# A change to a kernel

A Trainium2 kernel in raw Bass. Each change is traced through the code before it is run; then its result is given, and at the end why.

## The inputs

From the reference program:

~~~python
D_MODEL = 1024
BATCH = 1
SEQ = 512
DEPTH = 1
EPS = 1e-6
CHUNK = 128
SSD_INNER = D_MODEL
SSD_HEADDIM = 64
SSD_HEADS = SSD_INNER // SSD_HEADDIM
SSD_GROUPS = 2
SSD_STATE = 128
SSD_CONV = 4
SSD_CONV_DIM = SSD_INNER + 2 * SSD_GROUPS * SSD_STATE
LRU_WIDTH = D_MODEL
LRU_BLOCKS = 4
LRU_BLOCK = LRU_WIDTH // LRU_BLOCKS
LRU_CONV = 4
LRU_C = 8.0
RET_HEADS = 4
RET_QK_DIM = D_MODEL // (2 * RET_HEADS)
RET_V_DIM = D_MODEL // RET_HEADS
RET_WIDTH = RET_HEADS * RET_V_DIM
ROPE_BASE = 10000.0
FFN_DIM = 3 * D_MODEL
FFN_CONV = 3
N_BRANCHES = 3
IN_SPLITS = (SSD_INNER, SSD_CONV_DIM, SSD_HEADS, LRU_WIDTH, LRU_WIDTH,
             RET_HEADS * RET_QK_DIM, RET_HEADS * RET_QK_DIM, RET_WIDTH, RET_WIDTH,
             N_BRANCHES * D_MODEL)
IN_PROJ_DIM = sum(IN_SPLITS)
DEPTH_2 = 2
N_A_LAYERS = DEPTH_2 // 2
N_B_LAYERS = DEPTH_2 - N_A_LAYERS
D_FF = 2816
FFN_HALF = 0.5
MEM_TOKENS = 256
MEM_HEADS = 4
MEM_HEAD_DIM = 64
MEM_WIDTH = MEM_HEADS * MEM_HEAD_DIM
def setup_inputs(seed=0):
    out = dict(first_inputs(seed))
    for name, value in second_inputs(seed + 1).items():
        if name != "x":
            out[name + "_2"] = value
    return out
def setup_inputs(seed=0):
    import zlib
    import numpy as np
    out = dict(_drawn_inputs(seed))
    spreads = {}
    factors = {'ssd_conv_b': 2.708,
     'ssd_norm': 3.94,
     'lru_b_a': 8.0,
     'lru_b_i': 8.0,
     'norm_ffn': 2.726,
     'ffn_conv_b': 3.8,
     'mem_norm_g_2': 8.0,
     'g_mem_q_2': 8.0,
     'g_mem_k_2': 8.0,
     'g_q_lora_2': 8.0,
     'g_q_nope_2': 8.0,
     'g_q_rope_2': 8.0,
     'kv_norm_g_2': 8.0,
     'g_ckv_2': 8.0,
     'g_k_nope_2': 8.0,
     'g_k_rope_2': 8.0}
    for name, (base, spread) in spreads.items():
        noise = np.random.default_rng([zlib.crc32(name.encode()), seed]).standard_normal(out[name].shape)
        drawn = base * np.exp(spread * noise) if base else spread * noise
        out[name] = __import__('jax').numpy.asarray(drawn.astype(out[name].dtype))
    for name, factor in factors.items():
        out[name] = (out[name] * factor).astype(out[name].dtype)
    return out
~~~

## The kernel

This version passes the check below. Parts that the changes do not touch are left out, as marked.

~~~python
from contextlib import ExitStack
import numpy as np
import concourse.bass as bass
from concourse import mybir
F32 = mybir.dt.float32
F32R = mybir.dt.float32r
I32 = mybir.dt.int32
ALU = mybir.AluOpType
ACT = mybir.ActivationFunctionType
AX = mybir.AxisListType
P = 128
S = 512
D = 1024
DT = D // P
CH = S // P
EPS = 1e-6
KB = 8
# ... lines 18 to 23 stand in the diff
RET_HEADS, RET_DK = 4, 128
F1 = 24
F2 = 22
MEM, MEM_HEADS, MEM_D = 256, 4, 64
MLA_HEADS, QK_DIM = 6, 192
# ... lines 29 to 54 left out
ST, PANELS = schedule()
POOL_RUNS = {"first": (ST["xbc"].n, ST["br0"].n),
# ... lines 57 to 70 left out
def split_count(n):
    return sum(split_by_pool(m) == split_by_pool(n) for m in range(n + 1))
def split_runs():
    edges = sorted({0, PANELS, *(a for a, _ in POOL_RUNS.values()), *(b + 1 for _, b in POOL_RUNS.values())})
    return [(a, b - 1) for a, b in zip(edges, edges[1:])]
# ... lines 76 to 82 stand in the diff
                ("cq", 3, 3 * P, S, (0, 1, 2, 3))]
class SmallNorm:
# ... lines 85 to 111 left out
def at(c, i, step):
    return c if i is None else i * step + c
# ... lines 114 to 119 left out
class Attention:
    def __init__(self, sems, heads, chunks, u0, t0, width, scale, pairs, probs, p_tok, scores, turned, outs, lag, stat,
# ... lines 122 to 124 left out
        self.heads, self.chunks, self.u0, self.t0, self.width, self.scale = heads, chunks, u0, t0, width, scale
# ... lines 126 to 134 left out
    def columns(self, u, which, e=None):
# ... lines 136 to 143 left out
        self.pairs, self.chunks, self.u0, self.t0, self.keys, self.scale = pairs, chunks, u0, t0, keys, scale
# ... lines 145 to 158 left out
    def columns(self, k, side, which, e=None):
# ... lines 160 to 165 left out
        self.sem, self.n, self.reg = sem, 0, None
# ... lines 167 to 176 left out
def build(nc, A, out):
    with ExitStack() as ctx:
        def sb(stack, name, shape, dt=F32):
            return stack.enter_context(nc.sbuf_tensor(name, shape, dt))
        def sem(name):
            return ctx.enter_context(nc.semaphore(name))
        raw = sb(ctx, "raw", [P, RAW, KB * P])
        w_hi = sb(ctx, "w_hi", [P, HL, KB * P], F32R)
        w_lo = sb(ctx, "w_lo", [P, HL, KB * P], F32R)
# ... lines 186 to 188 left out
        stage = sb(ctx, "stage", [P, 2, S])
        tmp = sb(ctx, "tmp", [P, 4, S])
        cpad = sb(ctx, "cpad", [P, 2, S + 4])
        acc = sb(ctx, "acc", [P, S])
# ... lines 193 to 198 left out
        with ExitStack() as one:
# ... lines 200 to 227 left out
                    scores = sb(r3, "ret_scores", [P, 2, CAUSAL])
                    rope_r = sb(r3, "rope_r", [P, 2, S])
# ... lines 230 to 237 stand in the diff
            ident_r = sb(one, "ident_r", [P, P], F32R)
            small = sb(one, "small", [P, 164])
# ... lines 240 to 242 left out
        with ExitStack() as two:
# ... lines 244 to 248 left out
            with ExitStack() as m:
                probs = sb(m, "probs", [P, 4, S])
                p_tok = sb(m, "p_tok", [P, 2, CH, S])
                qm = sb(m, "qm", [P, 2, S])
# ... lines 253 to 261 left out
                with ExitStack() as a:
# ... lines 263 to 266 left out
                    q_nope = sb(a, "q_nope", [P, MLA_HEADS, S])
                    k_nope = sb(a, "k_nope", [P, MLA_HEADS, S])
                    v_mla = sb(a, "v_mla", [P, CH, MLA_HEADS * P])
                    with ExitStack() as b:
                        mem_x1 = sb(b, "mem_x1", [P, DT, MEM])
                    with ExitStack() as b:
                        q_rope = sb(b, "q_rope", [P, MLA_HEADS // 2, S])
# ... lines 274 to 279 left out
        u_hi, u_lo = br_hi, br_lo
        half_rate, neg_rate, half_bias = small[:, 0:8], small[:, 64:72], (small[:, 48:56], small[:, 56:64])
        acs = acc[0:SSD_HEADS]
# ... lines 283 to 289 left out
        mem1_hi, mem1_lo = by_token(h_hi[:, 4:8]), by_token(h_lo[:, 4:8])
        mem_k1, mem_v1 = (spare[:, j].rearrange("p (a n) -> p a n", n=MEM) for j in range(2))
        mem_k1_whole = spare[:, 0]
# ... lines 293 to 296 left out
        class Joined:
            def __init__(self, first, last):
                self.first, self.last = first, last
            def __getitem__(self, at):
                return self.first[:, at[1]] if at[1] < H2 else self.last[:, at[1] - H2]
# ... lines 302 to 312 stand in the diff
        out_stored = sem("out_stored")
        consts_ready = sem("consts_ready")
        hi_ready = sem("hi_ready")
        lo_ready = sem("lo_ready")
        lo_by_pool = sem("lo_by_pool")
        panel_done = sem("panel_done")
        drained = sem("drained")
        posted = sem("posted")
        conv_done = sem("conv_done")
        dve_step = sem("dve_step")
# ... lines 323 to 326 left out
        h_ready = sem("h_ready")
# ... lines 328 to 338 left out
        acs_ready = sem("acs_ready")
        bcast_done = sem("bcast_done")
# ... lines 341 to 356 left out
        sin_in = sem("sin_in")
# ... lines 358 to 384 left out
        TURNED, OUTS = (AUX + 1, AUX + 2), (AUX + 3, AUX)
# ... lines 386 to 396 left out
        IDENT, ONES = mat["ident"], mat["ones"]
        eps_col = small[:, 160:161]
        whole = [(5, 0), (6, 0), (7, 0), (6, WIDTH[1])]
        def bank(t):
            return ps[:, t % BANKS]
        def lru_bank(b, m):
            return ps[:, AUX + m] if m < 4 else ps[:, (2 * b + m) % BANKS]
        def spread_bank(hd):
            return ps[:, AUX + hd % 2] if hd >= 2 else bank(ST["ssd_y"].t + 2 + hd)
        def vcol(name, c, i=None, step=0):
            return col(vec, VCOL[name] + c, i, step)
# ... lines 408 to 433 left out
        def lo_of(n):
            return lo_by_pool if split_by_pool(n) else lo_ready
        block = ctx.enter_context(nc.Block())
        @block.sync
        def _(sp):
# ... lines 439 to 446 stand in the diff
            sp.dma_start(vec[:, DT:], A["vec"][:, DT:]).then_inc(const_loaded, 16)
            for n in range(2, RAW):
                sp.dma_start(raw[:, n], wst[n]).then_inc(w_loaded[n], 16)
            def load(n, i=None):
                sp.wait_ge(lo_of(n), at(split_count(n), i, RAW))
                src = wst[n + RAW] if i is None else wst[bass.ds(i * RAW + (n + RAW), 1)].rearrange("a p n -> (a p) n")
                sp.dma_start(raw[:, n % RAW], src).then_inc(w_loaded[n % RAW], 16)
            for first, last in split_runs():
                last = min(last, PANELS - RAW - 1)
                rounds = (last - first + 1) // RAW
                if rounds > 1:
                    with sp.Fori(0, rounds) as i:
                        for n in range(first, first + RAW):
                            load(n, i)
# ... lines 461 to 466 stand in the diff
                first, last = POOL_RUNS[run]
                whole = (last - first + 1) // RAW
                def one(n, i=None):
                    pool.wait_ge(hi_ready, at(n + 1, i, RAW))
                    nc.gpsimd.tensor_tensor(w_lo[:, n % HL], raw[:, n % RAW], w_hi[:, n % HL].bitcast(F32), ALU.subtract)\
# ... lines 472 to 478 left out
            pool.wait_ge(posted, ST["br0"].s + 8)
            pool.dma_start(rope_r[:], A["rope_r"]).then_inc(side_loaded, 16)
            pool.wait_ge(side_loaded, 16)
            pool.dma_start(tmp[:], A["ret_decay"]).then_inc(side_loaded, 16)
            pool.wait_ge(side_loaded, 32)
            for c in range(DT):
                pool.wait_ge(posted, ST["br2"].s + c + 1)
                k = c // 2 + RET_HEADS * (c % 2)
                pool.dma_start(x_in[:, k], A["x"][:, k]).then_inc(x_again[k], 16)
            pool.wait_ge(posted, ST["s0a_out"].s + 8)
            pool.dma_start(mem_x[:], A["mem"]).then_inc(side_loaded, 16)
            pool.wait_ge(side_loaded, 48)
            split_run("conv")
            split_run("s1a")
            pool.wait_ge(posted, ST["s1a_out"].s + 8)
            pool.dma_start(mem_x1[:], A["mem"]).then_inc(side_loaded, 16)
            pool.wait_ge(side_loaded, 64)
# ... lines 496 to 506 stand in the diff
            norms = [0]
            hs = [0]
            late = [0]
            def three(dst, hi_w, lo_w, hi_x, lo_x, first, last):
# ... lines 511 to 513 left out
            def blocks(n, k):
                sl = slice(k * P, (k + 1) * P)
                return w_hi[:, n % HL, sl], w_lo[:, n % HL, sl]
            def bank_free(t, i=None, step=0):
                if t >= BANKS:
# ... lines 519 to 525 stand in the diff
                end = order[-1] if order else ktiles - 1
# ... lines 527 to 532 stand in the diff
                        pe.wait_ge(more[0], more[1](k))
                    mm = three(bank(t)[:, 0:cols], *blocks(n, k - part * KB), hi[:, k], lo[:, k],
                               k == 0, k == end)
                mm.then_inc(panel_done, 1)
            def gemm(name, hi, lo, ready=None, ktiles=KB, groups=None, after_first=None, more=None,
                     between=None, order=None):
                st, parts = ST[name], -(-ktiles // KB)
# ... lines 540 to 555 left out
            def norm_sum(ready, value, cols=S, tiles=DT):
# ... lines 557 to 559 left out
                nc.tensor.matmul(ps[:, AUX, 0:cols], ONES, acc[:, 0:cols], start=True, stop=True).then_inc(ss_done, 1)
                norms[0] += 1
                hs[0] += tiles
            def late_sum(two=False):
                late[0] += DT
                norm_sum(tile_squared, late[0], tiles=0)
                if two:
                    nc.tensor.matmul(ps[:, AUX + 1], ONES, spare[:, 0], start=True, stop=True).then_inc(ss_done, 1)
# ... lines 568 to 604 left out
            def normalised(name):
                pe.wait_ge(aux_used, spread_at[name])
# ... lines 607 to 609 left out
            def round_sums(r):
                dst, heads = aux_tile(), len(ROUNDS[r])
                ones = ONES[:, 0:32] if by_head(r) else mat["ones64"][:, 48:80]
                pe.wait_ge(act_squared, DT + heads * r + heads)
                for j in range(heads):
                    mm = nc.tensor.matmul(dst[32 * j:32 * j + 32, :], ones, square_slot[square_of(r, j)], start=True, stop=True)
                mm.then_inc(aux_done, 1)
                sum_at[r] = aux[0]
            def round_spread(r):
                pe.wait_ge(aux_used, sum_at[r])
                dst = [aux_tile() for _ in ROUNDS[r]]
                wide = P if by_head(r) else 64
                for first in range(0, P, wide):
                    for j in range(len(ROUNDS[r])):
                        rows, one = slice(32 * j, 32 * j + 32), 32 * j + first // 4
                        mm = nc.tensor.matmul(dst[j][first:first + wide, :], IDENT[rows, one:one + 1].to_broadcast([32, wide]),
                                              rows_rstd[r % 2][rows], start=True, stop=True)
                        if first + wide == P:
                            mm.then_inc(aux_done, 1)
                spread_at[r] = aux[0]
# ... lines 630 to 639 left out
            def att_value(a, value, hd):
                tile, first, last = a.tile(hd)
# ... lines 642 to 712 left out
            pe.wait_ge(acs_ready, 1)
# ... lines 714 to 729 left out
            def xs_turned(first, last):
                for j in range(first, last):
                    dst = aux_tile()
                    for c in range(CH):
                        mm = nc.tensor.transpose(dst[:, P * c:P * c + P], xbc[:, j, P * c:P * c + P], IDENT)
                    mm.then_inc(aux_done, 1)
# ... lines 736 to 745 stand in the diff
                if p == 0:
                    pe.wait_ge(grown_done, 2)
# ... lines 748 to 764 left out
            def y_carried(p):
                g = p // 4
                pe.wait_ge(state_taken, (CH - 1) * (g + 1))
                if p >= 5:
                    pe.wait_ge(posted, st.s + p - 1)
                elif p:
                    pe.wait_ge(posted, st.s + p)
# ... lines 772 to 777 left out
            pe.wait_ge(acs_ready, 2)
# ... lines 779 to 930 left out
            last = mem_att.n - 1
# ... lines 932 to 953 left out
            for g in range(3):
# ... lines 955 to 961 left out
                mm.then_inc(panel_done, 1)
# ... lines 963 to 968 left out
            def turn(tile):
                nc.tensor.matmul(aux_tile(), mat["half_turn"], tile, start=True, stop=True).then_inc(aux_done, 1)
            def v_turned_tiles(first):
                for hd in range(first, first + 2):
                    t = st.t + V_TILE[hd]
                    bank_free(t)
                    pe.wait_ge(drained, ST["ukv"].t + 2 * hd + 2)
# ... lines 976 to 978 left out
            def mem1_gemm(j):
                tile_part(st.n + MEM1_PANEL[j], st.t + MEM1_TILE[j], mem1_hi, mem1_lo, 0, 1, KB, ready=(h_ready, h_tile),
                          cols=MEM)
            def uq_gemm(g):
                n = st.n + UQ_PANEL[g]
                pe.wait_ge(lo_of(n), split_count(n))
                pe.wait_ge(lat_ready, 2)
                for m in range(min(2, 9 - 2 * g)):
                    t = st.t + UQ_TILE[2 * g + m]
                    bank_free(t)
                    for k in range(3):
                        mm = three(bank(t), *blocks(n, 3 * m + k), cq_hi[:, k], cq_lo[:, k], k == 0, k == 2)
                mm.then_inc(panel_done, 1)
            hs[0] += DT
            v_turned_tiles(0)
            uq_gemm(0)
            round_spread(0)
            round_sums(1)
            v_turned_tiles(2)
            uq_gemm(1)
# ... lines 999 to 1023 stand in the diff
                    for side in range(2):
                        mm = nc.tensor.matmul(dst[side][:, MEM * e:MEM * e + MEM],
                                              qm[half(side), j, mem_pairs.queries(k, e, 1)], mem_k1[half(side), j],
# ... lines 1027 to 1081 left out
                                              skip_group_check=c > 0)
                    mm.then_inc(mla_pairs.pv_done, 1)
            def pair_values(at_step):
# ... lines 1085 to 1098 stand in the diff
                    pe.wait_ge(aux_used, last_norms)
                if at_step + 2 < len(STEPS):
                    pair_scores(at_step + 2)
                if at_step:
                    pair_values(at_step - 1)
# ... lines 1104 to 1109 left out
        def _(act):
            norms, aux = [0], [0]
            def split(n, i=None, step=0):
                if n >= PANELS:
                    return
                r = n % RAW
                act.wait_ge(w_loaded[r], at(16 * (n // RAW + 1), i, 4 * step))
                if n >= HL:
                    act.wait_ge(panel_done, at(n - HL + 1, i, step))
                nc.scalar.activation(w_hi[:, n % HL], raw[:, r], ACT.Copy).then_inc(hi_ready, 1)
            def drain(n, t, dst, i=None, step=0, tstep=0, func=ACT.Copy, rows=slice(0, P), cols=S, bias=0.0, scale=1.0, src=None):
                act.wait_ge(panel_done, at(n + 1, i, step))
                src = bank(t) if src is None else src
                nc.scalar.activation(dst, src[rows, 0:cols], func, bias=bias, scale=scale).then_inc(drained, 1)
            def stage_slot(s, i=None, step=0):
                if s >= 2:
                    act.wait_ge(posted, at(s - 1, i, step))
                return stage[:, s % 2]
            def gemm(name, dst, func=ACT.Copy, parts=1, groups=None):
                st = ST[name]
                def body(i, o):
                    for b in range(4):
# ... lines 1132 to 1138 stand in the diff
                    body(None, o)
            def to_stage(name):
                return lambda c, i: stage_slot(ST[name].s + c, i, 4)
            def to_pad(name):
                def room(c, i):
                    cv = CV[name] + c
                    if cv >= 2:
                        act.wait_ge(conv_done, at(cv - 1, i, 4))
# ... lines 1147 to 1153 left out
            def round_squares(r, *tiles):
                for j, tile in enumerate(tiles):
                    nc.scalar.activation(square_slot[square_of(r, j)], tile, ACT.Square).then_inc(act_squared, 1)
            def round_root(r):
                aux[0] += 1
                act.wait_ge(aux_done, aux[0])
                nc.scalar.activation(rows_rstd[r % 2], ps[0:96, AUX + (aux[0] - 1) % 4], ACT.Sqrt, bias=eps_col[0:96],
                                     scale=1.0 / (P if by_head(r) else 64)).then_inc(rows_rooted, 1)
            def roots(*names):
                for name in names:
# ... lines 1164 to 1166 left out
                    nc.scalar.activation(small[:, n.stats], ps[:, AUX + (aux[0] - 1) % 4, 0:n.stats.stop - n.stats.start],
                                         ACT.Sqrt, bias=eps_col, scale=1.0 / n.dim).then_inc(small_rms, 1)
            def memory_root(r):
                aux[0] += 1
                act.wait_ge(aux_done, aux[0])
                nc.scalar.activation(r[:, 0:MEM], ps[:, AUX + (aux[0] - 1) % 4, 0:MEM], ACT.Sqrt, bias=eps_col,
                                     scale=1.0 / D).then_inc(mem_rms, 1)
            def att_copy(a, u):
# ... lines 1175 to 1177 left out
                nc.scalar.activation(a.p_tok[:, hd % 2, 0:w // P, q:q + P * a.chunks],
                                     src.rearrange("p (c n) -> p c n", n=P * a.chunks), ACT.Copy).then_inc(a.pt_copied, 1)
            def att_unit(a, u):
# ... lines 1181 to 1189 left out
                if u >= a.lag:
                    att_copy(a, u - a.lag)
# ... lines 1192 to 1203 stand in the diff
            nc.scalar.activation(small[0:16, 8:9], vcol("ssd_a_log", 0)[0:16], ACT.Exp).then_inc(sp_exp, 1)
            act.wait_ge(sp_in, 1)
# ... lines 1206 to 1209 left out
            for j in range(DT):
# ... lines 1211 to 1213 left out
                nc.scalar.activation(xb_hi[:, j], xb[:, j], ACT.Copy).then_inc(xb_cast, 1)
# ... lines 1215 to 1218 left out
                if j:
                    drain(st.n + j - 1, st.t + j - 1, sg[:, j - 1], func=ACT.Sigmoid)
            drain(st.n + DT - 1, st.t + DT - 1, sg[:, DT - 1], func=ACT.Sigmoid)
# ... lines 1222 to 1225 left out
            for b in range(LRU_BLOCKS):
                n, t = st.n + 3 * b, st.t + 6 * b
                split(n + 2)
                for m in range(2):
                    j = 2 * b + m
                    if b:
                        act.wait_ge(posted, st.s + 2 * b - 1 + m)
                    for g in range(2):
                        drain(n, t + 2 * m + g, tmp[:, m + 2 * g], func=ACT.Tanh, bias=half_bias[g][:, j:j + 1], scale=0.5,
                              src=lru_bank(b, 2 * m + g))
                    act.wait_ge(drained, t + 2 * m + 1)
                    nc.scalar.activation((acc, rstd)[m][:], tmp[:, m], ACT.Exp, bias=neg_rate[:, j:j + 1],
                                         scale=neg_rate[:, j:j + 1])
                    nc.scalar.activation(tmp[:, m], tmp[:, m], ACT.Tanh, bias=half_rate[:, j:j + 1],
                                         scale=half_rate[:, j:j + 1]).then_inc(lru_gate, 1)
# ... lines 1241 to 1451 left out
            for g in range(3):
# ... lines 1453 to 1458 left out
                for m in range(4):
                    hd = 2 * g + m // 2
                    drain(st.n + g, st.t + 4 * g + m, (q_nope if m % 2 else k_nope)[:, hd])
# ... lines 1462 to 1468 left out
            def v_copies(first):
                for hd in range(first, first + 2):
                    act.wait_ge(v_turned, hd + 1)
                    nc.scalar.activation(v_mla[:, :, P * hd:P * hd + P],
                                         bank(st.t + V_TILE[hd]).rearrange("p (c n) -> p c n", n=P), ACT.Copy)\
                        .then_inc(drained, 1)
            def uq_drain(g):
# ... lines 1476 to 1482 stand in the diff
                drain(n, st.t + MEM1_TILE[j], mem_k1[:, j] if j < 2 else mem_vt1[:, j - 2], cols=MEM)
            def drained_up_to(tile):
                act.wait_ge(drained, st.t + tile + 1)
            round_root(0)
            aux[0] += 3
# ... lines 1488 to 1520 stand in the diff
                w = a.width(k)
                for side in range(2):
                    act.wait_ge(a.pt_done, a.count(k, side))
                    src = ps[:, TURNED[side]][:, 0:a.chunks * w]
# ... lines 1525 to 1545 left out
        def _(dve):
# ... lines 1547 to 1549 left out
            def done(ins):
                steps.up(ins)
                dve.wait_ge(dve_step, steps.value())
            def split(n, i=None, step=0):
                if n >= PANELS or split_by_pool(n):
                    return
                dve.wait_ge(hi_ready, at(n + 1, i, step))
                v.tensor_tensor(w_lo[:, n % HL], raw[:, n % RAW], w_hi[:, n % HL].bitcast(F32), ALU.subtract)\
                    .then_inc(lo_ready, 1)
            def halves(hi, lo, src, sem=None):
                done(v.tensor_copy(hi, src))
                ins = v.tensor_tensor(lo, src, hi.bitcast(F32), ALU.subtract)
                if sem is None:
                    done(ins)
                else:
                    ins.then_inc(sem, 1)
            def drained_tile(t, i=None, step=0):
                dve.wait_ge(drained, at(t + 1, i, step))
            def x_gemm(name, post, nsteps, parts=1, groups=None):
                st = ST[name]
                split(st.n + 1)
                def body(i, o):
                    for b in range(4):
# ... lines 1573 to 1579 stand in the diff
                for o in groups or ():
                    body(None, o)
            def gemm(name, post, nsteps, parts=1, groups=None, before=None):
                st = ST[name]
                def body(i, o):
                    for b in range(4):
                        for part in range(parts):
                            split(st.n + (4 * o + b) * parts + part + 1, i, 4 * parts)
                        if post:
                            drained_tile(st.t + 4 * o + b, i, 4)
# ... lines 1590 to 1610 left out
            def scaled(n, t, dst, i=None, step=0, scale=rstd[:]):
                dve.wait_ge(panel_done, at(n + 1, i, step))
                v.tensor_tensor(dst, bank(t), scale, ALU.mult).then_inc(drained, 1)
            def times_gain(hi, lo, src, gain, sem):
                done(v.tensor_scalar(hi, src, gain, None, ALU.mult))
                v.scalar_tensor_tensor(out=lo, in0=src, scalar=gain, in1=hi.bitcast(F32), op0=ALU.mult, op1=ALU.subtract)\
                    .then_inc(sem, 1)
# ... lines 1618 to 1681 left out
            def att_unit(a, u):
# ... lines 1683 to 1693 left out
                for hd in a.due(u, 1):
                    tile, _, last = a.tile(hd)
                    if last:
                        att_out(a, tile)
# ... lines 1698 to 1704 stand in the diff
                    if old:
                        old(c, i)
                    ins = v.scalar_tensor_tensor(out=xt, in0=src, scalar=scale, in1=xt if base is None else base[:, c],
                                                 op0=ALU.mult, op1=ALU.add)
                    if gain is None:
                        ins.then_inc(posted, 1)
                        return
                    done(ins)
                    times_gain(pick(to[0], c, i, 4), pick(to[1], c, i, 4), xt, gain(c, i), posted)
                    square_sum(xt, tile_squared)
# ... lines 1715 to 1725 stand in the diff
            v.tensor_copy(ident_r[:], mat["ident"])
            v.tensor_copy(neg_r[:], mat["neg_lower"]).then_inc(consts_ready, 1)
# ... lines 1728 to 1740 left out
            drained_to = [acc[:], cpad[:, 0, 4:], cpad[:, 1, 4:], stage[:, 0], stage[:, 1], spare[:, 0], spare[:, 1], tmp[:, 0]]
# ... lines 1742 to 1752 left out
            def lru_low(c):
                dve.wait_ge(xb_cast, c + 1)
                v.tensor_tensor(xb_lo[:, c], xb[:, c], xb_hi[:, c].bitcast(F32), ALU.subtract).then_inc(conv_done, 1)
            def mix_tile(k):
                normalise(x, lambda k: vcol("norm_mix", k), h_hi, h_lo, (k,))
            for c in range(DT):
                scaled(st.n + c, st.t + c, drained_to[c])
# ... lines 1760 to 1826 left out
            ins.then_inc(acs_ready, 1)
            def br1_tiles(first, last):
                st = ST["br1"]
                for c in range(first, last):
                    split(st.n + c + 1)
                    drained_tile(st.t + c)
                    v.tensor_tensor(x[:, c], sg[:, c], stage[:, (st.s + c) % 2], ALU.mult).then_inc(posted, 1)
# ... lines 1834 to 1837 left out
            for g in range(SSD_GROUPS):
                src = aux_tile()
                v.tensor_tensor(cb[:, g].rearrange("p (c n) -> p c n", n=P), src.rearrange("p (c n) -> p c n", n=P),
                                mat["upper"].unsqueeze(1).to_broadcast([P, CH, P]), ALU.mult).then_inc(aux_used, 1)
# ... lines 1842 to 1851 left out
            v.tensor_tensor(tail, whole_chunk, acs_tok, ALU.subtract).then_inc(aux_used, 1)
            br1_tiles(6, 8)
            st = ST["ssd_y"]
            for j in range(DT):
                src = aux_tile()
                for c in range(CH):
                    ins = v.tensor_tensor(by_head(xs_tok[:, c, P * j:P * j + P]), by_head(src[:, P * c:P * c + P]),
# ... lines 1859 to 1865 stand in the diff
                    dve.wait_ge(tail_done, 1)
                for c in range(CH - 1):
# ... lines 1868 to 1870 left out
            def carry(g, c, b):
# ... lines 1872 to 1878 left out
                v.tensor_tensor(states[c][g], states[c][g], ps[:, b], ALU.add).then_inc(state_taken, 1)
            def pair_in(p):
# ... lines 1881 to 1884 left out
                drained_tile(st.t + (2 + 2 * p if p < DT - 2 else DT + p))
                done(v.scalar_tensor_tensor(out=y, in0=y, scalar=vcol("ssd_d", p), in1=stage[:, (st.s + p) % 2],
                                            op0=ALU.mult, op1=ALU.add))
                v.tensor_tensor(y[:, P:S], y[:, P:S], late, ALU.add).then_inc(posted, 1)
# ... lines 1889 to 2033 left out
            def unnormed(c, i):
                xt, z, final, gain = pick(x, c, i, 4), tmp[:, 2], vcol("norm_final", c, i, 4), gain2(0, 0)(c, i)
# ... lines 2036 to 2082 left out
            def memory_input(l, mem, r, hi, lo, tiles):
                for k in tiles:
                    h = acc[:, MEM * (k % 2):MEM * (k % 2) + MEM]
                    done(v.scalar_tensor_tensor(out=h, in0=mem[:, k], scalar=vcol("mem_norm_g_2", 8 * l + k),
                                                in1=r[:, 0:MEM], op0=ALU.mult, op1=ALU.mult))
                    halves(hi[:, k], lo[:, k], h, h_ready)
# ... lines 2089 to 2092 left out
            def memory_gain(which, l):
                return [vcol(f"g_mem_{which}_2", l)]
# ... lines 2095 to 2177 left out
            for k in range(2):
                halves(lat_hi[:, k], lat_lo[:, k], ckv[:, k], lat_ready if k else None)
            scaled(st.n + 2, st.t + 2, cq[:, 2])
# ... lines 2181 to 2188 stand in the diff
            c3 = 2 * np.pi - c1 - c2
            done(v.tensor_copy(angle, rope2[:, 0].bitcast(I32)))
            done(v.tensor_scalar(angle, angle, vcol("inv_freq", 0), None, ALU.mult))
            def rotary_table(k, quarter):
# ... lines 2193 to 2197 left out
                done(v.tensor_scalar(part, part, quarter * 2 * np.pi, 3.1415925, ALU.add, ALU.min))
                ins = v.tensor_scalar(rope2[:, k], part, -3.1415925, None, ALU.max)
                if k:
                    ins.then_inc(sin_in, 1)
# ... lines 2202 to 2220 stand in the diff
                done(v.tensor_tensor(tile, tile, rope2[:, 0], ALU.mult))
                v.tensor_tensor(tile, tile, turned, ALU.add).then_inc(aux_used, 1)
            def round_reciprocal(r):
                aux[0] += 1
                dve.wait_ge(rows_rooted, r + 1)
                v.reciprocal(rows_rstd[r % 2], rows_rstd[r % 2]).then_inc(aux_used, 1)
            def round_norms(gain, *tiles):
                for tile in tiles:
                    v.scalar_tensor_tensor(out=tile, in0=tile, scalar=gain, in1=aux_tile(), op0=ALU.mult, op1=ALU.mult)\
# ... lines 2230 to 2252 stand in the diff
                dve.wait_ge(a.scored, a.count(k, side))
                done(v.tensor_reduce(small[:, a.columns(k, side, 3)], score_bank(at_step, side)[:, 0:a.chunks * w].rearrange(
                    "p (e n) -> p e n", n=w), AX.X, ALU.max))
                v.tensor_scalar(small[:, a.columns(k, side, 0)], small[:, a.columns(k, side, 3)], -a.scale, None,
# ... lines 2257 to 2266 left out
            def pair_outs(at_step):
                a, k = STEPS[at_step]
                for tile in out_tiles(a, k) if a.ends_pair(k) else ():
                    dve.wait_ge(a.pv_done, a.t0 + tile + 1)
                    hi, lo = a.cat(tile)
# ... lines 2272 to 2284 stand in the diff
            clear_acc()
            x_gemm("wo1", residual(1.0, "wo1", gain2(1, 2), to=(h2_hi, h2_lo)), 3, groups=(0, 1))
            ffn("s1b", None, cut=H2 // 2)
def panels_of(w, ktiles=KB):
    k, n = w.shape
    parts = -(-ktiles // KB)
# ... lines 2291 to 2302 left out
def weight_stream(I):
# ... lines 2304 to 2306 left out
    part, o = {}, 0
    for name, n in names:
        part[name], o = w[:, o:o + n], o + n
# ... lines 2310 to 2324 left out
    n = CONV_T * P
    gb, gc, xt, qm = (panels_of(cw[:, a:b]) for a, b in ((0, n), (n, 2 * n), (2 * n, 3 * n), (3 * n, 3 * n + 256)))
# ... lines 2327 to 2333 stand in the diff
        half2 = F2 * P
        return [interleave(panels_of(w13[:, :half2]), panels_of(w13[:, half2:])), panels_of(w2, F2)]
# ... lines 2336 to 2345 left out
    uq = [blocks_of([blk(uq, k, c) for c in range(2 * g, min(2 * g + 2, 9)) for k in range(3)]) for g in range(5)]
# ... lines 2347 to 2350 left out
def tables():
# ... lines 2352 to 2367 left out
    return np.ascontiguousarray(np.stack(mats, 1)), rope, ret.astype(f), np.tile(freq, 4)
def kernel(**inputs):
    from concourse import bacc
    from concourse.bass_utils import run_bass_kernel_spmd
    I = {k: np.asarray(a) for k, a in inputs.items()}
# ... lines 2373 to 2376 left out
        I[name] = np.concatenate([I[name].reshape(-1), np.zeros(P - SSD_HEADS, np.float32)])
    for name in ("g_mem_q_2", "g_mem_k_2", "g_q_rope_2", "g_k_rope_2"):
        I[name] = np.repeat(I[name].reshape(-1, 1, 64), 2, 1)
# ... lines 2380 to 2387 left out
    A = {k: nc.dram_tensor("in_" + k, a.shape, mybir.dt.from_np(a.dtype), kind="ExternalInput").ap() for k, a in arrays.items()}
# ... lines 2389 to 2392 left out
~~~

## The check

Each version is built for the chip and then run in the instruction-level simulator with its race detector on. The run must end, and the outputs must be finite and agree with the reference within bounds. A version can fail by a data race, a semaphore race, a deadlock, NaN or inf, wrong values, a read of memory that it has not written, or a refusal by the build. The simulator fills memory that was never written with NaN and refuses most reads of bytes that still belong to an earlier tile. The race detector takes semaphore waits and drains, with what follows from them, as order. Queue order serves between TensorE's matmuls and transposes, except in the row-tile case below; on another engine it does not order a compute instruction's write after an earlier compute instruction's read, whatever the distance. It also counts as data races, when nothing orders them, two engines on one PSUM bank and 32-partition quadrant, reads included; two matmuls from different row tiles of one tiling mode into one bank and quadrant; and two Pool instructions in which different Q7 cores both read or both write the same 16 partitions, the cores being counted from each operand's start partition. A wait on an engine's compute instruction covers its earlier compute instructions. Most reads of SBUF or PSUM bytes last written under another tensor's name are refused, padding included.

## Change 1, to the kernel above

~~~diff
--- before.py
+++ after.py
@@ -18,6 +18,7 @@
 RAW, HL = 4, 2
 BANKS = 4
 AUX = 4
+HEAD = KB * P // 2
 SSD_HEADS, SSD_P, SSD_GROUPS = 16, 64, 2
 XBC = 12
 LRU_BLOCKS, LRU_C = 4, 8.0
@@ -76,7 +77,7 @@
 MEM1_PANEL, MEM1_TILE = (2, 3, 7, 8), (10, 11, 17, 18)
 UQ_PANEL, UQ_TILE = (0, 1, 4, 5, 6), (2, 3, 6, 7, 12, 13, 14, 15, 16)
 V_TILE = (0, 1, 4, 5, 8, 9)
-ROUNDS = [["k0", "k1", "k2"], ["k3", "k4", "k5"], ["qr0", "qr1", "qr2"], ["mq0", "mq1", "mk"], ["q0", "q1", "q2"],
+ROUNDS = [["k0", "k1", "k2"], ["k3", "k4", "k5"], ["mq0", "mq1", "mk"], ["qr0", "qr1", "qr2"], ["q0", "q1", "q2"],
           ["q3", "q4", "q5"]]
 SMALL_NORMS = [(f"m{w}{j}_0", 1, MEM_D, c, (2, 3)) for w, c in (("k", MEM), ("q", S)) for j in range(2)]
 SMALL_NORMS += [("ckv", 2, 2 * P, S, (0, 1, 2, 3)), ("krope", 1, 64, S, (0, 1, 2, 3)),
@@ -230,8 +231,8 @@
             with ExitStack() as r2:
                 xs_tok = sb(r2, "xs_tok", [P, CH, D])
                 xw_tok = sb(r2, "xw_tok", [P, CH - 1, D])
-                acs_hi = sb(r2, "acs_hi", [SSD_HEADS, S], F32R)
-                acs_lo = sb(r2, "acs_lo", [SSD_HEADS, S], F32R)
+                acs2 = sb(r2, "acs2", [64, S], F32R)
+                pick2 = sb(r2, "pick2", [64, SSD_HEADS], F32R)
             r2 = one.enter_context(ExitStack())
             sb(r2, "region2", [P, 3 * DT, S])
             spare = sb(one, "spare", [P, 2, S])
@@ -302,11 +303,14 @@
         gain_loaded = sem("gain_loaded")
         ones_loaded = sem("ones_loaded")
         const_loaded = sem("const_loaded")
+        head_hi = sem("head_hi")
+        head_lo = sem("head_lo")
+        u_cast = sem("u_cast")
         u_ready = sem("u_ready")
         taps_done = sem("taps_done")
         xb_cast = sem("xb_cast")
         squares_summed = sem("squares_summed")
-        x_loaded = [sem(f"x_loaded{k}") for k in range(DT)]
+        x_loaded = [sem(f"x_loaded{j}") for j in range(DT // 2)]
         w_loaded = [sem(f"w_loaded{r}") for r in range(RAW)]
         x_again = [sem(f"x_again{k}") for k in range(DT)]
         side_loaded = sem("side_loaded")
@@ -439,8 +443,8 @@
             wst = A["wstream"]
             sp.dma_start(vec[:, 0:DT], A["vec"][:, 0:DT]).then_inc(gain_loaded, 16)
             sp.dma_start(raw[:, 0], wst[0]).then_inc(w_loaded[0], 16)
-            for k in range(DT):
-                sp.dma_start(x[:, k], A["x"][:, k]).then_inc(x_loaded[k], 16)
+            for j in range(DT // 2):
+                sp.dma_start(x[:, 2 * j:2 * j + 2], A["x"][:, 2 * j:2 * j + 2]).then_inc(x_loaded[j], 16)
             sp.dma_start(mats[:, 0:2], A["mats"][:, 0:2]).then_inc(ones_loaded, 16)
             sp.dma_start(raw[:, 1], wst[1]).then_inc(w_loaded[1], 16)
             sp.dma_start(mats[:, 2:], A["mats"][:, 2:]).then_inc(const_loaded, 16)
@@ -461,6 +465,11 @@
                     first += rounds * RAW
                 for n in range(first, last + 1):
                     load(n)
+            last = ST["s1b_out"]
+            for t in range(DT):
+                sp.wait_ge(posted, last.s + t + 1)
+                sp.dma_start(out[:, t], x[:, t]).then_inc(out_stored, 16)
+            sp.wait_ge(out_stored, 16 * DT)
         @block.gpsimd
         def _(pool):
             def split_run(run):
@@ -496,11 +505,6 @@
             pool.dma_start(rope2[:, 0].bitcast(I32), A["positions"].to_broadcast([P, S])).then_inc(side_loaded, 16)
             pool.wait_ge(side_loaded, 80)
             split_run("mla")
-            last = ST["s1b_out"]
-            for t in range(DT):
-                pool.wait_ge(posted, last.s + t + 1)
-                pool.dma_start(out[:, t], x[:, t]).then_inc(out_stored, 16)
-            pool.wait_ge(out_stored, 16 * DT)
         @block.tensor
         def _(pe):
             aux = [0]
@@ -519,7 +523,10 @@
                     pe.wait_ge(drained, at(t - BANKS + 1, i, step))
             def tile_part(n, t, hi, lo, part, parts, ktiles, i=None, nstep=0, tstep=0, ready=None, cols=S, more=None,
                           between=None, order=None):
-                pe.wait_ge(lo_of(n), at(split_count(n), i, nstep))
+                if n == 0:
+                    pe.wait_ge(head_lo, 1)
+                else:
+                    pe.wait_ge(lo_of(n), at(split_count(n), i, nstep))
                 if part == 0:
                     bank_free(t, i, tstep)
                 ks = order or range(part * KB, min(part * KB + KB, ktiles))
@@ -527,6 +534,8 @@
                 for k in ks:
                     if between and k == between[0]:
                         between[1]()
+                    if n == 0 and P * k == HEAD:
+                        pe.wait_ge(lo_of(n), 1)
                     if ready:
                         pe.wait_ge(ready[0], ready[1](k))
                     if more and more[1](k):
@@ -736,10 +745,8 @@
             def spread(hd):
                 if hd >= 4:
                     pe.wait_ge(grown_done, hd - 1)
-                sel = ident_r[0:16, hd:hd + 1].to_broadcast([16, P])
-                dst = spread_bank(hd)
-                nc.tensor.matmul(dst, sel, acs_hi[:], start=True, stop=False)
-                nc.tensor.matmul(dst, sel, acs_lo[:], start=False, stop=True).then_inc(bcast_done, 1)
+                nc.tensor.matmul(spread_bank(hd), pick2[:, hd:hd + 1].to_broadcast([64, P]), acs2[:], start=True, stop=True)\
+                    .then_inc(bcast_done, 1)
             def y_diag(p):
                 t = y_tile(p)
                 bank_free(t)
@@ -999,25 +1006,24 @@
             round_spread(1)
             v_turned_tiles(4)
             mem1_gemm(0)
+            mem1_gemm(1)
+            uq_gemm(2)
             round_sums(2)
-            mem1_gemm(1)
+            uq_gemm(3)
             round_spread(2)
+            round_sums(3)
+            uq_gemm(4)
+            round_spread(3)
+            round_sums(4)
             turn(krope[:, 0])
-            uq_gemm(2)
-            round_sums(3)
-            uq_gemm(3)
-            round_spread(3)
-            normalised(2)
-            turn(q_rope[:, 0])
-            round_sums(4)
-            uq_gemm(4)
             mem1_gemm(2)
             round_spread(4)
             round_sums(5)
-            turn(q_rope[:, 1])
+            normalised(3)
+            turn(q_rope[:, 0])
             mem1_gemm(3)
+            round_spread(5)
             memory_turned(st.t + MEM1_TILE[2] + 1, mem_vt1, 0)
-            turn(q_rope[:, 2])
             def memory_scores(k, dst):
                 j = mem_pairs.pair(k)
                 for e in range(2):
@@ -1085,14 +1091,14 @@
                 a, k = STEPS[at_step]
                 if a.ends_pair(k):
                     (memory_values_of if a is mem_pairs else mla_values_of)(k)
-            normalised(3)
             pe.wait_ge(drained, ST["wo1"].t)
             pair_scores(0)
             pair_scores(1)
-            round_spread(5)
             memory_turned(st.t + MEM1_TILE[3] + 1, mem_vt1, 1)
+            for j in range(1, MLA_HEADS // 2):
+                turn(q_rope[:, j])
             last_norms = aux[0]
-            assert (last_norms - 4) % 4 == TURNED[0] - AUX
+            assert (last_norms - 4) % 4 == TURNED[0] - AUX, last_norms
             pe.wait_ge(aux_used, last_norms - 2)
             for at_step, (a, k) in enumerate(STEPS):
                 if at_step == 2:
@@ -1132,7 +1138,8 @@
                         for part in range(parts):
                             n = st.n + (4 * o + b) * parts + part
                             split(n + 1, i, 4 * parts)
-                        drain(n, st.t + 4 * o + b, dst(4 * o + b, i), i, 4 * parts, 4, func)
+                        if n < PANELS - 1 or i is not None:
+                            drain(n, st.t + 4 * o + b, dst(4 * o + b, i), i, 4 * parts, 4, func)
                 if groups is None:
                     repeat(act, name, 4, body)
                 for o in groups or ():
@@ -1192,12 +1199,19 @@
                 if u == a.n - 1:
                     for late in range(a.n - a.lag, a.n):
                         att_copy(a, late)
-            split(0)
+            act.wait_ge(w_loaded[0], 16)
+            nc.scalar.activation(w_hi[:, 0, 0:HEAD], raw[:, 0, 0:HEAD], ACT.Copy).then_inc(head_hi, 1)
+            act.wait_ge(gain_loaded, 16)
             for k in range(DT):
-                act.wait_ge(x_loaded[k], 16)
+                act.wait_ge(x_loaded[k // 2], 16)
+                nc.scalar.activation(u_hi[:, k], x[:, k], ACT.Copy, scale=vcol("norm_mix", k)).then_inc(u_cast, 1)
+                if k == 0:
+                    nc.scalar.activation(w_hi[:, 0, HEAD:], raw[:, 0, HEAD:], ACT.Copy).then_inc(hi_ready, 1)
+            split(1)
+            for k in range(DT):
+                if k == DT // 2:
+                    split(2)
                 nc.scalar.activation(x_squares[k], x[:, k], ACT.Square).then_inc(act_squared, 1)
-            split(1)
-            split(2)
             act.wait_ge(consts_ready, 1)
             split(3)
             root()
@@ -1476,7 +1490,7 @@
                 n = st.n + UQ_PANEL[g]
                 split(n + 1)
                 for k in range(2 * g, min(2 * g + 2, 9)):
-                    drain(n, st.t + UQ_TILE[k], q_rope[:, k] if k < 3 else q_nope[:, k - 3])
+                    drain(n, st.t + UQ_TILE[k], q_rope[:, k - 2] if 2 <= k < 5 else q_nope[:, k if k < 2 else k - 3])
             def mem1_drain(j):
                 n = st.n + MEM1_PANEL[j]
                 split(n + 1)
@@ -1488,33 +1502,33 @@
             act.wait_ge(drained, st.t)
             round_squares(1, *(k_nope[:, hd] for hd in range(3, 6)))
             v_copies(0)
-            act.wait_ge(h_ready, 5 * DT)
             uq_drain(0)
             round_root(1)
             aux[0] += 3
             v_copies(2)
+            act.wait_ge(h_ready, 5 * DT)
             uq_drain(1)
-            drained_up_to(UQ_TILE[2])
-            round_squares(2, *(q_rope[:, j] for j in range(3)))
             v_copies(4)
             mem1_drain(0)
-            round_root(2)
-            aux[0] += 4
             mem1_drain(1)
             drained_up_to(MEM1_TILE[1])
-            round_squares(3, qm[:, 0], qm[:, 1], mem_k1_whole)
+            round_squares(2, qm[:, 0], qm[:, 1], mem_k1_whole)
             uq_drain(2)
+            round_root(2)
+            aux[0] += 3
+            drained_up_to(UQ_TILE[4])
+            round_squares(3, *(q_rope[:, j] for j in range(3)))
+            uq_drain(3)
             round_root(3)
-            aux[0] += 4
+            aux[0] += 3
             drained_up_to(UQ_TILE[5])
             round_squares(4, *(q_nope[:, hd] for hd in range(3)))
-            uq_drain(3)
+            uq_drain(4)
             round_root(4)
-            uq_drain(4)
+            aux[0] += 4
             drained_up_to(UQ_TILE[8])
             round_squares(5, *(q_nope[:, hd] for hd in range(3, 6)))
             mem1_drain(2)
-            aux[0] += 3
             round_root(5)
             mem1_drain(3)
             def pair_copies(a, k):
@@ -1573,7 +1587,10 @@
                         c = 4 * o + b
                         for part in range(parts):
                             split(st.n + c * parts + part + 2, i, 4 * parts)
-                        drained_tile(st.t + c, i, 4)
+                        if st.n + c * parts + parts < PANELS or i is not None:
+                            drained_tile(st.t + c, i, 4)
+                        else:
+                            dve.wait_ge(panel_done, PANELS)
                         post(c, i)
                 if groups is None:
                     repeat(dve, name, 4, body, (steps, 4 * nsteps))
@@ -1698,7 +1715,8 @@
             def residual(scale, name, gain, base=None, to=(h_hi, h_lo), old=None):
                 st = ST[name]
                 def post(c, i):
-                    src = stage[:, (st.s + c) % 2]
+                    whole_out = gain is None and i is None and c == DT - 1
+                    src = bank(st.t + c) if whole_out else stage[:, (st.s + c) % 2]
                     xt = pick(x, c, i, 4)
                     if base is not None:
                         dve.wait_ge(x_again[c], 16)
@@ -1715,11 +1733,19 @@
                 return post
             v.memset(cpad[:, :, 0:4], 0.0)
             v.memset(eps_col, EPS)
-            split(0)
+            dve.wait_ge(head_hi, 1)
+            v.tensor_tensor(w_lo[:, 0, 0:HEAD], raw[:, 0, 0:HEAD], w_hi[:, 0, 0:HEAD].bitcast(F32), ALU.subtract)\
+                .then_inc(head_lo, 1)
             dve.wait_ge(gain_loaded, 16)
             for k in range(DT):
-                dve.wait_ge(x_loaded[k], 16)
-                times_gain(u_hi[:, k], u_lo[:, k], x[:, k], vcol("norm_mix", k), u_ready)
+                dve.wait_ge(x_loaded[k // 2], 16)
+                dve.wait_ge(u_cast, k + 1)
+                v.scalar_tensor_tensor(out=u_lo[:, k], in0=x[:, k], scalar=vcol("norm_mix", k), in1=u_hi[:, k].bitcast(F32),
+                                       op0=ALU.mult, op1=ALU.subtract).then_inc(u_ready, 1)
+                if k == 0:
+                    dve.wait_ge(hi_ready, 1)
+                    v.tensor_tensor(w_lo[:, 0, HEAD:], raw[:, 0, HEAD:], w_hi[:, 0, HEAD:].bitcast(F32), ALU.subtract)\
+                        .then_inc(lo_ready, 1)
             split(1)
             dve.wait_ge(ones_loaded, 16)
             dve.wait_ge(const_loaded, 32)
@@ -1859,7 +1885,9 @@
                                           per_head(dt_tok[:, 16 * c + 2 * j:16 * c + 2 * j + 2]), ALU.mult)
                 ins.then_inc(aux_used, 1)
                 if j == 0:
-                    halves(acs_hi[:], acs_lo[:], acs[:], acs_ready)
+                    v.memset(acs2[:].bitcast(F32), 0.0)
+                    done(v.tensor_tensor(pick2[:], IDENT[0:64, 0:16], IDENT[0:64, 32:48], ALU.add))
+                    halves(acs2[0:16], acs2[32:48], acs[:], acs_ready)
             def weigh(g):
                 if g == 0:
                     dve.wait_ge(aux_used, aux[0])
@@ -2181,8 +2209,12 @@
             split(st.n + 4)
             drained_tile(st.t + 2)
             squares("cq", *(cq[:, k] for k in range(3)))
+            scaled(st.n + 3, st.t + 3, qm[:, 0])
+            split(st.n + 5)
+            scaled(st.n + 4, st.t + 4, qm[:, 1])
+            split(ST["ukv"].n + 1)
             dve.wait_ge(side_loaded, 80)
-            angle, turns, part = cpad[:, 0, 4:], cpad[:, 1, 4:], acc[:]
+            angle, turns, part = cpad[:, 0, 4:], cpad[:, 1, 4:], stage[:, 0]
             magic = 1.5 * 2.0 ** 23
             c1 = 6.28125
             c2 = float(np.float32(np.round((2 * np.pi - c1) * 2.0 ** 20) / 2.0 ** 20))
@@ -2202,19 +2234,15 @@
                 else:
                     done(ins)
             rotary_table(0, 0.25)
-            scaled(st.n + 3, st.t + 3, qm[:, 0])
-            split(st.n + 5)
             rotary_table(1, 0.0)
-            scaled(st.n + 4, st.t + 4, qm[:, 1])
-            split(ST["ukv"].n + 1)
             reciprocals("cq")
+            dve.wait_ge(panel_done, st.n + 5)
+            dve.wait_ge(side_loaded, 64)
+            memory_input(1, mem_x1, spare[:, 0], mem1_hi, mem1_lo, range(0, 4))
             small_norm("cq", [cq[:, k] for k in range(3)], [vcol("g_q_lora_2", k) for k in range(3)])
             small_results()
-            dve.wait_ge(panel_done, st.n + 5)
             for k in range(3):
                 halves(cq_hi[:, k], cq_lo[:, k], cq[:, k], lat_ready if k == 2 else None)
-            dve.wait_ge(side_loaded, 64)
-            memory_input(1, mem_x1, spare[:, 0], mem1_hi, mem1_lo, range(DT))
             def turn(tile):
                 turned = aux_tile()
                 done(v.tensor_tensor(turned, turned, rope2[:, 1], ALU.mult))
@@ -2230,23 +2258,23 @@
                         .then_inc(aux_used, 1)
             gk, gq, gr = vcol("g_k_nope_2", 0), vcol("g_q_nope_2", 0), vcol("g_q_rope_2", 0)
             round_reciprocal(0)
+            memory_input(1, mem_x1, spare[:, 0], mem1_hi, mem1_lo, range(4, 8))
             round_norms(gk, *(k_nope[:, hd] for hd in range(3)))
             round_reciprocal(1)
             round_norms(gk, *(k_nope[:, hd] for hd in range(3, 6)))
             round_reciprocal(2)
+            round_norms(*memory_gain("q", 1), qm[:, 0], qm[:, 1])
+            round_norms(*memory_gain("k", 1), mem_k1_whole)
+            round_reciprocal(3)
             round_norms(gr, *(q_rope[:, j] for j in range(3)))
+            round_reciprocal(4)
             dve.wait_ge(sin_done, 1)
             turn(krope[:, 0])
-            round_reciprocal(3)
-            round_norms(*memory_gain("q", 1), qm[:, 0], qm[:, 1])
-            round_norms(*memory_gain("k", 1), mem_k1_whole)
-            turn(q_rope[:, 0])
-            round_reciprocal(4)
             round_norms(gq, *(q_nope[:, hd] for hd in range(3)))
             round_reciprocal(5)
-            turn(q_rope[:, 1])
+            turn(q_rope[:, 0])
+            round_norms(gq, *(q_nope[:, hd] for hd in range(3, 6)))
             memory_values(mem_v1, 0)
-            turn(q_rope[:, 2])
             def pair_max(at_step, side):
                 a, k = STEPS[at_step]
                 w = a.width(k)
@@ -2272,13 +2300,14 @@
                     halves(hi, lo, out_bank(tile), a.pv_taken)
             pair_max(0, 0)
             pair_max(0, 1)
-            round_norms(gq, *(q_nope[:, hd] for hd in range(3, 6)))
             memory_values(mem_v1, 1)
             for at_step in range(len(STEPS)):
                 for side in range(2):
                     pair_norm(at_step, side)
                     if at_step + 1 < len(STEPS):
                         pair_max(at_step + 1, side)
+                if at_step < 2:
+                    turn(q_rope[:, at_step + 1])
                 if at_step >= 2:
                     pair_outs(at_step - 2)
             pair_outs(len(STEPS) - 1)
@@ -2327,7 +2356,8 @@
     conv = np.stack([gc, xt, gb], 1).reshape(-1, P, KB * P)
     ukv = I["w_ukv_2"]
     uq = I["w_uq_2"].reshape(-1, MLA_HEADS, QK_DIM)
-    uq = np.concatenate([uq[:, :, P:].reshape(-1, MLA_HEADS * 64), uq[:, :, :P].reshape(-1, MLA_HEADS * P)], 1)
+    uq = np.concatenate([uq[:, :2, :P].reshape(-1, 2 * P), uq[:, :, P:].reshape(-1, MLA_HEADS * 64),
+                         uq[:, 2:, :P].reshape(-1, (MLA_HEADS - 2) * P)], 1)
     kr = I["w_kr_2"]
     def ffn(l, j):
         w13, w2 = I["ffn_w13_2"][l, j], I["ffn_w2_2"][l, j]
~~~

### Trace

1. Hunks in order.
 - `HEAD = 512`; `ROUNDS` 2 and 3 swapped.
 - `acs_hi`/`acs_lo` become `acs2 [64,S]` and `pick2 [64,16]`.
 - New semaphores `head_hi`, `head_lo`, `u_cast`; `x_loaded` shrinks to four, with paired x loads.
 - Output stores move from the Pool queue to SP.
 - `tile_part` gets two-stage waits for n == 0; `spread` becomes one K=64 matmul.
 - PE order of uq, mem1, rounds and turns changes; the turns of `q_rope[1]` and `[2]` come after `memory_turned`.
 - The last drain is skipped on ACT, and DVE reads the last bank itself.
 - ACT and DVE prologues split panel 0 and share the u cast.
 - `uq_drain` has a new column mapping; the `h_ready` wait moves.
 - DVE: `scaled` qm before rotary, `part` in `stage[:,0]`, `memory_input` in two halves, new round order, turns inside the step loop.
 - Host: `uq` columns reordered.

2. Panel 0. ACT writes `w_hi[:,0,0:512]` (head_hi 1), u_hi[0] (u_cast 1), `w_hi[:,0,512:]` (hi_ready 1), then u_hi[1..7]. DVE waits head_hi 1 and writes the lo head (head_lo 1); u_lo[0] waits u_cast 1; the tail waits hi_ready 1 and gives lo_ready 1. PE waits head_lo 1 for k = 0..3. At k = 4, 128*4 == HEAD, it waits `lo_of(0)` 1. Head_lo implies head_hi, and u_ready follows the cast. Does the n == 0 branch get a symbolic i? The DVE side of this gemm runs `for c in range(DT)` unrolled; the PE call is left out. SP reloads raw[0] on lo_ready 1, which follows both DVE reads and, through hi_ready, both ACT reads. Nothing open in the printed lines.

3. x pairs: sem j covers tiles 2j and 2j+1; both engines wait `x_loaded[k // 2]` 16. ACT waits gain_loaded before the AP scale; ACTIVATE takes a [P,1] scale pointer in the Trainium skill's ScalarE page. The lo part is x*gain - hi, so hi + lo keeps the value.

4. Could `split(2)` before squares 4..7 stall? It waits panel_done 1. Panel 0 needs u_ready 8, head_lo and lo_ready 1, none behind a square. It would stall only if PE wanted act_squared 8 inside panel 0; those PE lines are left out.

5. acs2. DVE memsets all 64 rows, `done` on pick2 covers the memset, then hi goes to rows 0..15 and lo to rows 32..47. pick2[r,c] is 1 at r == c or r == 32+c, so K=64 sums hi + lo exactly as the two matmuls did. Rows 16..31 and 48..63 are zeros on both sides. Starts are 0 and 32; the two inputs of the lo op both start at 0. acs_ready on lo covers pick2. Size falls from 4096 bytes to 2112 per partition. Closed.

6. UQ mapping. Host columns: nope 0,1; rope 0..2; nope 2..5. Drains: k=0,1 to q_nope[0,1]; k=2..4 to q_rope[0..2]; k=5..8 to q_nope[2..5]. Squares of q_rope wait UQ_TILE[4] (drain 2), q_nope 0..2 wait UQ_TILE[5], q_nope 3..5 wait UQ_TILE[8]. PE panel order is 0,1,2,3,4,5,6,7,8 and ACT's is the same; tiles rise 10,11,12,13,14,15,16,17,18. Agrees.

7. mem_x1 and q_rope share bytes through successive `b` stacks. ACT's h_ready 5*DT wait now stands before uq_drain(1), the first writer of q_rope; uq_drain(0) writes only q_nope, in `a`. Does that wait form a cycle? DVE's tiles 4..7 follow round_reciprocal(0), which needs root 0, issued earlier on ACT. No cycle. mem_k1 aliases spare[:,0], the r operand; mem1_drain(0) follows the wait.

8. Aux order, with sums4 at position p. PE: sums4 p, krope p+1, spread4 p+2..4, sums5 p+5, q0 p+6, spread5 p+7..9, memory_turned p+10, p+11, turns p+12, p+13. ACT: +3 between roots 0-1, 1-2, 2-3, 3-4, and +4 before root 5, matching p to p+5. DVE: rec4, krope, three norms, rec5, q0, three norms, values 0, values 1, turn 1, turn 2. The same. Slot reuse: p+5 needs p+1 used, p+6 needs p+2, p+10 needs p+6; each has its consumer on DVE ahead of anything later. The total number of tiles is unchanged, so the assert keeps its residue 1.

9. Last turns. last_norms = p+13 sits in bank 4, p+12 in bank 7. Waiting last-2 frees banks 5 and 6 (TURNED); OUTS banks 7 and 4 wait last_norms at step 2. DVE does the turns at the ends of steps 0 and 1; its pair_max(2) needs scores 2, which PE issues at step 0. No cycle. Do scores 2 and 3 read q_rope[1] or [2] before they are turned? Memory pairs hold 2 pairs of 4 query chunks, two chunks per step by `MEM * e`, so four memory steps; the STEPS list is left out. Scores from step 4 are issued after the wait.

10. Square slots: squares r follow root r-1, hence after PE's sums r-1. rows_rstd[r%2] is rewritten after spread r-2, because sums r follows it on PE. Closed.

11. Last output. ACT skips only n == PANELS-1 with i None. DVE waits panel_done PANELS when st.n + 7*3 + 3 == PANELS and reads bank(st.t+7). No engine touches that bank then; nothing awaits the missing drained. A VectorE read of PSUM beside an SBUF input is legal. SP stores wait posted per tile and out_stored 128.

12. `part = stage[:, 0]`: who else holds it during rotary? The stage drains of s1a_out were consumed by DVE and posted. Whether square_slot or `squares("cq")` lies in stage stands in left-out lines. Similarly split(ukv.n + 1) now precedes sin_in; ACT's wait for sin_in is also left out. Neither is shown to fail.

13. Counts, aliases, columns and banks agree in the printed lines. The riskiest new access is uq_drain's write to q_rope over mem_x1, closed by `act.wait_ge(h_ready, 5 * DT)` before uq_drain(1). What remains is the unseen holder of stage[:,0] and ACT's place for the sine. The forecast is a pass, with a data race the likeliest alternative.

Verdict before the run: it passes the check (chance of passing: 69 in 100).

### Result

The version passed the check.

## Why change 1 passed

A near version failed with a data race:

~~~text
RaceCondition: Single-core race (core 0)
WRITE(acc) without proper synchronization with prior op READ(acc) which is DVE instruction #1949, but this WRITE is only synchronized with DVE instructions through #1948.
Prior Instruction I-16864 : DVE TensorScalarPtr wait:S[dve_step]>=853 out=[dt.float32@rope2_set+512:[[1024, 128], [1, 512]]] in=[dt.float32@acc_set:[[512, 128], [1, 512]], -3.1415925] op0=AluOpType.max reverse0=False op1=AluOpType.bypass reverse1=False apply_transpose=False is_tensor_scalar_addr=False is_scalar_tensor_tensor=False is_tensor_tensor_scan=False negate_second_output=False  update:S[sin_in]++1
[cut]
~~~

From that version to this one:

~~~diff
--- before.py
+++ after.py
@@ -2215,5 +2215,5 @@
             split(ST["ukv"].n + 1)
             dve.wait_ge(side_loaded, 80)
-            angle, turns, part = cpad[:, 0, 4:], cpad[:, 1, 4:], acc[:]
+            angle, turns, part = cpad[:, 0, 4:], cpad[:, 1, 4:], stage[:, 0]
             magic = 1.5 * 2.0 ** 23
             c1 = 6.28125
~~~

The place most easily broken is the scratch of the sine table. `rotary_table(1, 0.0)` ends in `v.tensor_scalar(rope2[:, k], part, -3.1415925, None, ALU.max)`, which takes `ins.then_inc(sin_in, 1)` and no `done`. Change 1 moved `memory_input(1, mem_x1, ..., range(0, 4))` up behind it, with only `reciprocals("cq")` and two waits between. Its first write is `h = acc[:, MEM * (k % 2):...]`.

With `part` in `acc[:]`, that write follows a read on the same engine with nothing waited on. The message fits: prior READ(acc) is DVE #1949, a TensorScalarPtr with op max that updates `sin_in`, and the WRITE is synchronized only through #1948. The message does not name the writer; likely it is `memory_input`'s first write to `h`. The check's rule decides: off TensorE, queue order does not order a compute instruction's write after an earlier compute instruction's read.

`part = stage[:, 0]` removes the shared bytes. `acc`'s earlier rotary accesses are gone, and `h` meets no unfinished read of the table code.

The kernel before the change also had `part` in `acc[:]`. There `memory_input` came after `halves(cq_hi[:, k], ...)`, whose `done(v.tensor_copy(hi, src))` waits on a later DVE instruction and so covers the read.

On a chip. No chip run of this version is shown, and a pass in the simulator leaves that open.

The trace in hindsight. The forecast was right. The deciding place was only brushed: step 12 asked who else holds `stage[:,0]`, but never why `part` had to leave `acc`, nor that `memory_input` writes `acc` right after an instruction that bumps only `sin_in`. Step 13 named the `q_rope` over `mem_x1` write as riskiest; its closing wait is real, but the near version broke elsewhere. Steps 2, 4 and 12 rested on left-out lines, and step 9 did not see the `STEPS` list. For the simulator, the pass settles the holder of `stage[:,0]`, the place of ACT's sine against `split(ST["ukv"].n + 1)`, and the act_squared question of step 4.

To carry over. When a block is moved up on VectorE, check each scratch buffer it writes against the last reads of the code now before it, above all a read whose instruction increments another engine's semaphore and has no `done`.
